# A change to a kernel

A Trainium2 kernel in Tile. Each change is traced through the code before it is run; then its result is given, and at the end why.

## The inputs

From the reference program:

~~~python
D_MODEL = 1024
BATCH = 1
SEQ = 512
DEPTH = 2
CHUNK = 64
Q_BLOCK = 128
N_A_LAYERS = DEPTH // 2
N_B_LAYERS = DEPTH - N_A_LAYERS
SSM_GROUP = 16
SSM_GROUPS = D_MODEL // SSM_GROUP
SSM_STATE = 64
DT_MIN = 0.001
DT_MAX = 0.1
N_HEADS = 16
QK_NOPE_DIM = 64
QK_ROPE_DIM = 32
V_HEAD_DIM = 64
Q_LORA_RANK = 256
KV_LORA_RANK = 256
ROPE_THETA = 10000.0
ATTN_SCALE = 1.0 / math.sqrt(QK_NOPE_DIM + QK_ROPE_DIM)
D_FF = ((8 * D_MODEL + 3 * 256 - 1) // (3 * 256)) * 256
EPS = 1e-6
kernel_name = "yoco_s5_mla_adaln_encoder"
~~~

The reference program's inputs, by name, type and shape:

~~~text
x: float32 [1, 512, 1024]
c: float32 [1, 1024]
positions: int32 [1, 512]
ada_w: float32 [2, 1024, 6144]
ada_b: float32 [2, 6144]
norm1_g: float32 [2, 1024]
norm2_g: float32 [2, 1024]
ffn_w_gate: float32 [2, 1024, 2816]
ffn_w_up: float32 [2, 1024, 2816]
ffn_w_down: float32 [2, 2816, 1024]
s5_lam_re: float32 [1, 64, 64]
s5_lam_im: float32 [1, 64, 64]
s5_log_dt: float32 [1, 64]
s5_b_re: float32 [1, 64, 64, 16]
s5_b_im: float32 [1, 64, 64, 16]
s5_c_re: float32 [1, 64, 16, 64]
s5_c_im: float32 [1, 64, 16, 64]
s5_d: float32 [1, 1024]
s5_w_glu: float32 [1, 1024, 1024]
s5_b_glu: float32 [1, 1024]
kv_ada_w: float32 [1024, 2048]
kv_ada_b: float32 [2048]
kv_norm_g: float32 [1024]
w_kv_a: float32 [1024, 288]
kv_a_norm_g: float32 [256]
w_kv_b: float32 [256, 2048]
k_nope_norm_g: float32 [64]
k_rope_norm_g: float32 [32]
mla_w_dq: float32 [1, 1024, 256]
mla_q_norm_g: float32 [1, 256]
mla_w_uq: float32 [1, 256, 1536]
mla_q_nope_norm_g: float32 [1, 64]
mla_q_rope_norm_g: float32 [1, 32]
mla_w_o: float32 [1, 1024, 1024]
~~~

## The kernel

This version passes the check below. Parts that the changes do not touch are left out, as marked.

~~~python
import heapq
import itertools
from contextlib import ExitStack
import numpy as np
import concourse.bass as bass
import concourse.tile as tile
from concourse import mybir
from concourse.masks import make_identity
F32 = mybir.dt.float32
F32R = mybir.dt.float32r
I32 = mybir.dt.int32
AF = mybir.ActivationFunctionType
ALU = mybir.AluOpType
AX = mybir.AxisListType
P = 128
D = 1024
S = 512
F = 2816
KT = D // P
FT = F // P
H = 16
NOPE = 64
ROPE = 32
VD = 64
QK = NOPE + ROPE
EPS = 1e-6
SCALE = float(np.float32(1.0 / np.sqrt(QK)))
MAGIC = 12582912.0
NEG = -1e30
SIN_C = [1.0, -1.66666666e-01, 8.33333188e-03, -1.98409588e-04, 2.75255616e-06, -2.38893151e-08]
COS_C = [1.0, -0.5, 4.16666651e-02, -1.38888676e-03, 2.47998825e-05, -2.71811842e-07]
EXP_C = [1.0, 0.5, 1.66666667e-01, 4.16666667e-02, 8.33333333e-03, 1.38888889e-03, 1.98412698e-04]
ARENA = 128
class Scratch:
    def __init__(self, trunk, kb):
        self.trunk, self.kb, self.tiles = trunk, kb, {}
    def tile(self, shape, dt, tag, name=None):
        if tag not in self.tiles:
            self.tiles[tag] = self.trunk.at(self.kb, shape, dt)
            self.kb += -(-4 * int(np.prod(shape[1:])) // 32) / 32
        return self.tiles[tag]
class Trunk:
    def __init__(self, ctx, tc, io, out, dbg=None):
# ... lines 44 to 51 left out
        self.const = ctx.enter_context(tc.tile_pool(name="const", bufs=1))
        self.ring = ctx.enter_context(tc.tile_pool(name="ring", bufs=3))
        self.tmp = ctx.enter_context(tc.tile_pool(name="tmp", bufs=2))
        self.psum = None
        self.banks(ps=2, pb=2, tb=3, ac=1)
        self.xT = self.const.tile([P, KT, S], F32, tag="xT", name="xT")
        self.ctx = ctx
    def name(self, s):
        self.n += 1
        return f"{s}_{self.n}"
    def banks(self, **split):
        if self.psum:
            self.psum.__exit__(None, None, None)
        self.split_ = split
        self.psum = self.tc.tile_pool(name=self.name("psum"), bufs=1, space=bass.MemoryType.PSUM, reuse_waits="tile")
        self.psum_ = self.psum.__enter__()
    def traced(self):
        return self.nc.cur_bb.bb.instructions[-1]
    def in_order(self, fn, *args):
        traced = self.nc.cur_bb.bb.instructions
        n = len(traced)
        with self.tc.issue_after(self.queued) if self.queued else ExitStack():
            fn(*args)
        mine = [i for i in traced[n:] if i.engine == self.ident_mm.engine]
        self.queued = mine[-1] if mine else self.queued
    def ps(self, tag="ps"):
        return self.psum_.tile([P, 512], F32, tag=tag, name=self.name(tag), bufs=self.split_[tag])
    def at(self, kb, shape, dt=F32):
        key = (kb, tuple(shape), str(dt))
        if key not in self.placed:
            nm = f"a{int(kb)}"
            self.placed[key] = self.nc.alloc_sbuf_tensor_at(self.name(nm), list(shape), dt,
                                                            offset=self.base + int(kb * 1024)).ap()
        return self.placed[key]
    def tiles(self, kb, n, dt=F32R):
        return [self.at(kb + 2 * k, [P, S], dt) for k in range(n)]
    def tick(self, us):
        self.clock += us
        while self.due and self.due[0][0] <= self.clock:
            heapq.heappop(self.due)[2]()
    def later(self, us, fn):
        heapq.heappush(self.due, (self.clock + us, next(self.order), fn))
    def chain(self, steps):
        left = list(steps)
        def go():
            left.pop(0)[1]()
            if left:
                self.later(left[0][0], go)
        self.later(left[0][0], go)
        return left
    def settle(self, left, n=0):
        while len(left) > n:
            self.clock = max(self.clock, self.due[0][0])
            heapq.heappop(self.due)[2]()
    def transpose(self, out, in_, ident):
        self.nc.tensor.transpose(out=out, in_=in_, identity=ident)
        self.tick(0.107)
    def cst(self, shape, dt=F32, name="c"):
        nm = self.name(name)
        return self.const.tile(shape, dt, tag=nm, name=nm)
    def dump(self, key, ap):
        if key in self.dbg:
            self.nc.sync.dma_start(out=self.dbg[key], in_=ap)
    def mul(self, eng, out, a, b):
        return eng.tensor_tensor(out=out, in0=a, in1=b, op=ALU.mult)
    def add(self, eng, out, a, b):
        eng.tensor_tensor(out=out, in0=a, in1=b, op=ALU.add)
    def sub(self, eng, out, a, b):
        eng.tensor_tensor(out=out, in0=a, in1=b, op=ALU.subtract)
    def poly(self, eng, out, x, coefs):
        eng.tensor_scalar(out=out, in0=x, scalar1=coefs[-1], scalar2=None, op0=ALU.mult)
        for c in reversed(coefs[1:-1]):
            eng.scalar_tensor_tensor(out=out, in0=out, scalar=c, in1=x, op0=ALU.add, op1=ALU.mult)
        eng.tensor_scalar(out=out, in0=out, scalar1=coefs[0], scalar2=None, op0=ALU.add)
    def expm1(self, pool, x, n, want_exp=True):
        v = self.nc.vector
        it = iter(range(9))
        t = lambda dt=F32: pool.tile([P, n], dt, tag=f"e{next(it)}", name=self.name("e"))
# ... lines 130 to 143 left out
    def sincos(self, pool, ang, n):
        v = self.nc.vector
        it = iter(range(9))
        t = lambda: pool.tile([P, n], F32, tag=f"sc{next(it)}", name=self.name("t"))
# ... lines 148 to 163 left out
    def rsqrt(self, pool, ss, n, inv_d, tag):
        v = self.nc.vector
        var = pool.tile([P, n], F32, tag=tag + "v", name=self.name("var"))
        sh = pool.tile([P, n], I32, tag=tag + "s", name=self.name("sh"))
        y = pool.tile([P, n], I32, tag=tag + "y", name=self.name("y"))
        t = pool.tile([P, n], F32, tag=tag + "t", name=self.name("t"))
# ... lines 170 to 200 left out
    def vectors(self, pool):
        nc, io = self.nc, self.io
        rows = pool.tile([P, P], F32, tag="rows_a", name="rows_a")
        at = 0
        for key, n in (("norm1_g", 16), ("norm2_g", 16), ("kv_norm_g", 8), ("s5_b_glu", 8), ("kv_a_norm_g", 2), ("mla_q_norm_g", 2)):
            ap = io[key]
            src = ap.rearrange("(r p) -> r p", p=P) if len(ap.shape) == 1 else ap.rearrange("l (r p) -> (l r) p", p=P)
            nc.scalar.dma_start(out=rows[at:at + n], in_=src)
            at += n
        rows_b = pool.tile([P, P], F32, tag="rows_b", name="rows_b")
# ... lines 211 to 222 left out
    def ada_rows(self, jobs, place):
        nc, v = self.nc, self.nc.vector
        tiles, self.put_off = {}, []
        def load(n, k):
            src, col0, _ = jobs[n]
            tiles[n, k] = place(n, k)
            nc.sync.dma_start(out=tiles[n, k], in_=src[k * P:(k + 1) * P, col0:col0 + 1024])
        def pair(n, i):
            if i == 0:
                self.rows_acc = self.ps("ac")
            ks = (2 * i, 2 * i + 1)
            ws = [tiles.pop((n, k)) for k in ks]
            last = None
            for j in (3, 2, 1, 0):
                with self.after(last):
                    last = nc.tensor.matmul(self.rows_acc[32 * j:32 * j + 32], lhsT=self.csil[:, ks[j // 2]:ks[j // 2] + 1].to_broadcast([P, 32]),
                                            rhs=ws[j // 2][:, j % 2 * 512:j % 2 * 512 + 512], start=(i == 0), stop=(i == 3)).ins
        def close(at):
            row = self.tmp.tile([P, 512], F32, tag="t1", name=self.name("adrow"))
# ... lines 242 to 253 left out
        steps = []
        for n, (_, _, at) in enumerate(jobs):
            steps += [lambda n=n, i=i: pair(n, i) for i in range(4)]
            steps.append(lambda at=at: close(at))
        return load, steps
    def ada_jobs(self, jobs, w, new, ahead=3):
        nc, v = self.nc, self.nc.vector
        loads = [(src[k * P:(k + 1) * P, col0:col0 + n * P], n) for src, col0, at, n in jobs for k in range(KT)]
        tiles, ends = [], []
        def load():
            if loads:
                src, n = loads.pop(0)
                tiles.append(w(n))
                nc.sync.dma_start(out=tiles[-1], in_=src)
        def product(at, n, k):
            x = tiles.pop(0)
            if k == 0:
                self.acc_ = new(n)
            acc = self.acc_
            if k == 0:
                v.tensor_scalar(out=acc, in0=x, scalar1=self.csil[:, 0:1], scalar2=None, op0=ALU.mult)
            else:
                v.scalar_tensor_tensor(out=acc, in0=x, scalar=self.csil[:, k:k + 1], in1=acc, op0=ALU.mult, op1=ALU.add)
            load()
            if k == KT - 1:
                for a in range(0, n, 4):
                    t = self.tmp.tile([P, 16, 32], F32, tag="t1", name=self.name("at"))
                    v.transpose(out=t.rearrange("a b c -> a (b c)"), in_=acc[:, a * P:(a + 4) * P])
                    if not ends:
                        self.part_ = self.const.tile([P, 8, 4], F32, tag="part", name=self.name("part"), bufs=2)
                    o = at + a - (ends[0] if ends else at)
                    v.tensor_reduce(out=self.part_[:, o:o + 4].rearrange("a m b -> a (m b)"), in_=t, axis=AX.X, op=ALU.add)
                    ends.append(at + a)
                if len(ends) == 2:
                    self.later(3.0, flush)
        def flush():
            if not ends:
                return
            lo, n = ends[0], 4 * len(ends)
            ends.clear()
            pt = self.ps("st")[:, 0:n]
            with self.tc.issue_after(self.last_mm):
                for b in range(4):
                    nc.tensor.matmul(pt[32 * b:32 * b + 32], lhsT=self.fold, rhs=self.part_[:, 0:n, b], start=True, stop=True)
            self.add(v, self.mod[:, lo:lo + n], pt, self.adab[:, lo:lo + n])
        for _ in range(ahead):
            yield load
        for _, _, at, n in jobs:
            for k in range(KT):
                yield lambda at=at, n=n, k=k: product(at, n, k)
        yield flush
    def turned(self, x, half, t, u):
        g = self.nc.gpsimd
        both = lambda a: a.unsqueeze(1).to_broadcast([P, 2, 32])
        self.mul(g, t, x, x)
        self.add(g, u, t[:, 0], t[:, 1])
        self.mul(g, u, u, half)
        self.sub(g, u, half, u)
        self.mul(g, t, x, both(u))
        self.add(g, x, x, t)
    def powers(self, eng, x, t):
        eng.memset(x[:, 0, 0], 1.0)
        eng.memset(x[:, 0, 1], 0.0)
        for lo in (1, 2, 4):
            n = [P, lo, 2, 32]
            a = lambda i: x[:, lo:lo + 1, i:i + 1].to_broadcast(n)
            b, y = x[:, 1:1 + lo], x[:, 1 + lo:1 + 2 * lo]
            t1, t2 = (i[:, 0:lo] for i in t)
            self.mul(eng, t1, a(0), b)
            self.mul(eng, t2, a(1), b)
            self.sub(eng, y[:, :, 0], t1[:, :, 0], t2[:, :, 1])
            self.add(eng, y[:, :, 1], t1[:, :, 1], t2[:, :, 0])
    def s5(self, ada):
# ... lines 327 to 329 left out
        with ExitStack() as es:
            sp = es.enter_context(tc.tile_pool(name="s5c", bufs=1))
            early = Scratch(self, W0 + 24)
            wait = lambda ins: tc.issue_after(ins.ins)
            t32 = lambda nm: early.tile([P, 32], F32, tag=nm)
            lam = early.tile([96, P], F32, tag="lam", name="lam")
            nc.sync.dma_start(out=lam[0:32].rearrange("a (b n) -> a b n", b=2),
                              in_=io["s5_lam_re"].rearrange("o (b a) n -> a (o b) n", b=2))
            nc.sync.dma_start(out=lam[32:64].rearrange("a (b n) -> a b n", b=2),
                              in_=io["s5_lam_im"].rearrange("o (b a) n -> a (o b) n", b=2))
            ldt = sp.tile([96, 2], F32, tag="ldt", name="ldt")
            nc.sync.dma_start(out=ldt[64:96], in_=io["s5_log_dt"].rearrange("o (b a) -> a (o b)", b=2))
            braw = self.at(U0, [32, 2, 2, 1024])
            nc.sync.dma_start(out=braw[:, 0], in_=io["s5_b_re"].rearrange("o (b a) n p -> a (o b) (n p)", b=2))
            nc.sync.dma_start(out=braw[:, 1], in_=io["s5_b_im"].rearrange("o (b a) n p -> a (o b) (n p)", b=2))
            craw = self.at(V0, [P, 2, 2, 4, 64])
            for i, key in enumerate(("s5_c_re", "s5_c_im")):
                nc.sync.dma_start(out=craw[:, i], in_=io[key].rearrange("o (b t a) p n -> (o a p) b t n", b=2, t=4))
            xj = self.at(X0, [P, 8, 512])
            xv = io["x"].rearrange("o (c j) (h f) -> h (o c) j f", j=8, h=2)
            for h in range(2):
                nc.sync.dma_start(out=xj[h * 64:(h + 1) * 64], in_=xv[h])
            def place(n, k):
                if k % 4 < 3 and (n > 1 or k < 4):
                    return self.ring.tile([P, 1024], F32, tag="raw", name=self.name("adaw"), bufs=3)
                if k % 4 == 3 and (n > 1 or k < 4):
                    return sp.tile([P, 1024], F32, tag="adaw", name=self.name("adaw"))
                return self.at(V0 + 28 if k == 7 else V0 + 12 + 4 * (k - 4), [P, 1024])
            parts = len(ada)
            load, ada = self.ada_rows(ada, place)
            loads = iter([(n, k) for n in range(parts) for k in range(KT)])
            fetch = lambda n=1: [load(*x) for x in itertools.islice(loads, n)]
            ada = iter(ada)
            count = itertools.count()
            def step(n=1):
                for f in itertools.islice(ada, n):
                    f()
                    part, i = divmod(next(count), 5)
                    if i < 4 and not (part == 1 and i > 1):
                        fetch(2)
# ... lines 370 to 374 left out
            lt = early.tile([P, 96], F32, tag="lt", name="lt")
# ... lines 376 to 383 left out
            def residual(ft, q):
                px = self.ps("pb")
                for j in range(4):
                    nc.tensor.transpose(out=px[:, j * P:(j + 1) * P], in_=xj[:, q * 4 + j, ft * P:(ft + 1) * P], identity=self.ident)
                dst = self.xT.rearrange("a (b f) (c q j) -> a f q b c j", b=2, q=2, j=4)[:, ft, q]
                for b in range(2):
                    nc.scalar.copy(out=dst[:, b], in_=px.rearrange("a (j b c) -> a b c j", j=4, b=2)[:, b])
# ... lines 391 to 403 left out
            pw = sp.tile([P, 9, 2, 32], F32, tag="pw", name="pw")
            pw_r, pw_i = pw[:, :, 0], pw[:, :, 1]
            pw_s, pw_d = (sp.tile([P, 9, 32], F32, tag=n, name=n) for n in ("pw_s", "pw_d"))
# ... lines 407 to 424 left out
            pt = lambda n: [early.tile([P, 4, 2, 32], F32, tag=n + i) for i in "12"]
# ... lines 426 to 448 left out
            sel = sp.tile([P, 2, 2], F32, tag="sel", name="sel")
# ... lines 450 to 454 left out
            r8 = sp.tile([P, 32], F32, tag="r8", name="r8")
# ... lines 456 to 458 left out
            rr = [sp.tile([P, 8, 64], F32, tag=f"rr{i}", name=f"rr{i}") for i in range(2)]
# ... lines 460 to 463 left out
            one, far = (sp.tile([P, 9, 2, 32], F32, tag=n, name=n) for n in ("one", "far"))
            early.kb = V0 + 24
            tmp2, gt = [early.tile([P, 2, 32], F32, tag=n) for n in ("g1", "g2")], pt("gt")
            x = one[:, 1]
            a = early.tile([P, 2, 32], F32, tag="cs")
# ... lines 469 to 479 left out
            tn = lambda n: sp.tile([P, 9, 32], F32, tag=n, name=n)
# ... lines 481 to 486 left out
            def vmap(q):
                for h in range(2):
                    gs = slice(q * 8 + h * 4, q * 8 + h * 4 + 4)
                    for i, (c, t) in enumerate(((c_s, pw_r), (c_i, pw_s), (c_r, pw_d))):
                        last = self.mul(g, vv[q][:, i, h * 4:h * 4 + 4], mat(c, gs),
                                        t[:, 0:8, gs].rearrange("a r g -> a g r").unsqueeze(3).to_broadcast(n4))
                return last
            turns = [[sp.tile([P, 8, 64], F32, tag=t, name=t) for t in ("tc", "ts")],
                     *([self.at(X0 + kb + 2 * i, [P, 8, 64]) for i in range(2)] for kb in (8, 4))]
            def tables(q):
# ... lines 497 to 502 left out
                k1, k2 = (self.tmp.tile([P, 8, 64], F32, tag="t0", name=self.name("k")) for _ in range(2))
# ... lines 504 to 517 left out
            ss = early.tile([P, 8], F32, tag="ss", name="ss")
            for r in range(8):
                junk = self.tmp.tile([P, 512], F32, tag="t1", name=self.name("junk"))
                nc.scalar.activation(out=junk, in_=xj[:, r], func=AF.Square, accum_out=ss[:, r:r + 1])
            pair = early.tile([P, P], F32, tag="pair", name="pair")
# ... lines 523 to 534 left out
            drow = early.tile([8, 4, 2, 16], F32, tag="drow", name="drow")
# ... lines 536 to 539 left out
            eye = early.tile([P, 16], F32, tag="eye", name="eye")
            v.tensor_reduce(out=eye, in_=self.ident.rearrange("k (a p) -> k p a", p=16), axis=AX.X, op=ALU.add)
            dsk = sp.tile([P, 8, 16], F32, tag="dsk", name="dsk")
# ... lines 543 to 545 left out
            dp = es.enter_context(tc.tile_pool(name="s5d", bufs=1, space=bass.MemoryType.DRAM))
            kk = [self.at(X0 + 2 * i, [P, 2, 15, 16]) for i in range(2)]
            tt = [sp.tile([P, 8, 2, 8, 16], F32, tag="tt", name="tt")] + [self.at(W0 + 8 * q, [P, 8, 2, 8, 16]) for q in range(1, 4)]
            def kernels(q):
# ... lines 550 to 561 left out
                kd = dp.tile([8, 2, 16, 15, 16], F32, tag=f"kd{q}", name=f"kd{q}")
# ... lines 563 to 570 left out
            for q in range(8):
# ... lines 572 to 581 left out
                for i in range(2):
# ... lines 583 to 586 left out
                    copied = nc.scalar.copy(out=ww[q // 2][:, i, here].rearrange("a g n -> a (g n)"), in_=pq)
                with wait(done), tc.issue_after(mapped):
                    if q in (0, 2, 3, 4, 5, 6):
                        step()
                with wait(copied):
                    nc.scalar.activation(out=xn[:, :, 7 - q], in_=xj[:, q].rearrange("a (g p) -> a g p", p=16), func=AF.Copy,
                                         scale=rs[:, q:q + 1])
                with wait(done), wait(copied):
                    residual(q // 2, q % 2)
            with wait(turn):
# ... lines 597 to 599 left out
            mc = sp.tile([P, 2, 8], F32, tag="mc", name="mc")
# ... lines 601 to 606 left out
            sgu = sp.tile([P, 2, 32, 2], F32, tag="sgu", name="sgu")
# ... lines 608 to 629 left out
            def sums(q):
                zs[q] = [self.ps("zz") for _ in range(2)]
                for i in range(2):
                    for j in range(8):
                        for b in range(2):
                            nc.tensor.matmul(zs[q][i][b * 64:(b + 1) * 64, j * 64:(j + 1) * 64], lhsT=ww[q][:, i, j, b * 64:(b + 1) * 64],
                                             rhs=u[:, q * 8 + j, b], start=True, stop=True)
                nc.scalar.copy(out=rr[q % 2][:, :, 1:64], in_=r8[:, q * 8:q * 8 + 8].unsqueeze(2).to_broadcast([P, 8, 63]))
            def turned(q, back):
                z_r, z_i = (t.rearrange("a (g c) -> a g c", c=64) for t in zs[q])
                tc_, ts_ = turns[q % 3]
                m = [self.tmp.tile([P, 8, 64], F32, tag="t1", name=self.name("m")) for _ in range(2)]
# ... lines 642 to 656 left out
            def scan(q):
                for t in zs[q]:
                    v.tensor_tensor_scan(out=t, data0=rr[q % 2].rearrange("a g c -> a (g c)"), data1=t, initial=0.0,
                                         op0=ALU.mult, op1=ALU.add)
            py = {}
            def intra(q):
                py[q] = self.ps("ad")
                for j in range(4):
                    gp = q * 4 + j
                    for b in range(2):
                        nc.tensor.matmul(py[q][b * 64:(b + 1) * 64, j * P:(j + 1) * P], lhsT=u[:, gp, b],
                                         rhs=tt[q // 2][:, gp % 8, b].rearrange("a i p -> a (i p)"), start=(j == 0), stop=False)
# ... lines 669 to 691 left out
            def behind(fn, q):
                nonlocal turn
                with wait(turn):
                    turn = fn(q)
# ... lines 696 to 761 left out
            do(inter, 7)
            assert next(ada, None) is None
            self.dump("u", u)
            self.dump("gel", gel)
    def wsplit(self, shape, src, dst=None):
        nc = self.nc
        raw = self.ring.tile(shape, F32, tag="raw", name=self.name("raw"), bufs=3)
        wh, wl = dst or [self.wring.tile(shape, F32R, tag=t, name=self.name(t)) for t in ("wh", "wl")]
        self.last_raw = nc.sync.dma_start(out=raw, in_=src).ins
        flat = lambda t: t.rearrange("a k m -> a (k m)")
        nc.scalar.copy(out=flat(wh), in_=flat(raw))
        self.sub(self.low, flat(wl), flat(raw), flat(wh).bitcast(F32))
        return wh, wl
    def wblock(self, w, k0, nk, m0, mw=P, dst=None):
        return self.wsplit([P, nk, mw], w[k0 * P:(k0 + nk) * P, m0:m0 + mw].rearrange("(k p) m -> p k m", p=P), dst)
    def mm3(self, out, lhs, rhs, start, stop):
        mm = self.nc.tensor.matmul
        mm(out, lhsT=lhs[0], rhs=rhs[0], start=start, stop=False)
        mm(out, lhsT=lhs[0], rhs=rhs[1], start=False, stop=False)
        self.last_mm = mm(out, lhsT=lhs[1], rhs=rhs[0], start=False, stop=stop).ins
        self.tick(3 * max(0.107, rhs[0].shape[-1] * 0.000422))
    def split(self, hi, lo, src):
        self.nc.scalar.copy(out=hi, in_=src)
        self.nc.vector.tensor_tensor(out=lo, in0=src, in1=hi.bitcast(F32), op=ALU.subtract)
    def product(self, out, blocks, act, sl):
        at, n = 0, sum(b[0].shape[1] for b in blocks)
        for wh, wl in blocks:
            for k in range(wh.shape[1]):
                hi, lo = act(at)
                self.mm3(out, (wh[:, k], wl[:, k]), (hi[:, sl], lo[:, sl]), at == 0, at == n - 1)
                at += 1
    HALVES = (slice(0, 256), slice(256, 512))
    ALL = slice(0, 512)
    def square(self, m, sl):
        nc = self.nc
        n = sl.stop - sl.start
        if m == 0:
            if sl.start == 0:
                self.sums = self.tmp.tile([P, S], F32, tag="sums", name=self.name("sums"), bufs=1)
            nc.scalar.activation(out=self.sums[:, sl], in_=self.xT[:, m, sl], func=AF.Square)
            return
        sq = self.tmp.tile([P, n], F32, tag="t1", name=self.name("sq"))
        nc.scalar.activation(out=sq, in_=self.xT[:, m, sl], func=AF.Square)
        self.add(nc.vector, self.sums[:, sl], self.sums[:, sl], sq)
    def norm(self, sl, parts):
# ... lines 807 to 810 left out
        def rms():
            st["ps"] = self.ps("st")
            pt = st["ps"][:, 256:256 + n]
            for t in range(n):
                o = sl.start + t * P
                nc.tensor.matmul(pt[:, t:t + 1], lhsT=self.sums[:, o:o + P], rhs=self.ones[:, 0:1], start=True, stop=True)
            r = self.rsqrt(self.tmp, pt, n, 1.0 / D, "st")
            st["diag"] = self.tmp.tile([P, n, P], F32, tag="diag", name=self.name("diag"), bufs=1)
            for t in range(n):
                nc.vector.tensor_scalar(out=st["diag"][:, t], in0=self.ident, scalar1=r[:, t:t + 1], scalar2=None, op0=ALU.mult)
        def spread():
            st["rb"] = st["ps"][:, 0:w]
            nc.tensor.matmul(st["rb"], lhsT=self.ones, rhs=st["diag"].rearrange("a t p -> a (t p)"), start=True, stop=True)
        return self.chain([(1.7, rms), (3.1, spread)] + [(0.3 if i == 0 else 0.68, lambda f=f: f(st["rb"])) for i, f in enumerate(parts)])
    def gain(self, g, scale):
        t = self.cst([P, 8], name="sg")
        self.nc.vector.scalar_tensor_tensor(out=t, in0=scale, scalar=1.0, in1=g, op0=ALU.add, op1=ALU.mult)
        return t
    def modulate(self, sg, shift, hi, lo, sl):
        nc, v = self.nc, self.nc.vector
        def part(k, rb):
            t = self.tmp.tile([P, sl.stop - sl.start], F32, tag="t0", name=self.name("xs"))
            v.scalar_tensor_tensor(out=t, in0=self.xT[:, k, sl], scalar=sg[:, k:k + 1], in1=rb, op0=ALU.mult, op1=ALU.mult)
            nc.scalar.activation(out=hi[k][:, sl], in_=t, func=AF.Identity, bias=shift[:, k:k + 1])
            self.last_mod = v.scalar_tensor_tensor(out=lo[k][:, sl], in0=t, scalar=shift[:, k:k + 1], in1=hi[k][:, sl].bitcast(F32),
                                                   op0=ALU.add, op1=ALU.subtract).ins
        return [lambda rb, k=k: part(k, rb) for k in range(KT)]
    def residual(self, m, src, gate, sl):
        self.nc.vector.scalar_tensor_tensor(out=self.xT[:, m, sl], in0=src, scalar=gate[:, m:m + 1], in1=self.xT[:, m, sl],
                                            op0=ALU.mult, op1=ALU.add)
    def outputs(self, blocks, act, done, tail, between):
        for m in range(KT - tail):
            pt = self.ps()
            self.product(pt, blocks(m), act, self.ALL)
            done(m, pt, self.ALL)
        last = [(m, self.ps()) for m in range(KT - tail, KT)]
        for h, sl in enumerate(self.HALVES):
            for m, pt in last:
                self.product(pt[:, sl], blocks(m), act, sl)
                done(m, pt[:, sl], sl)
            between(h)
    def spread_out(self, steps, start, every, gate):
        steps = iter(steps)
        def one():
            step = next(steps, None)
            if step:
                with ExitStack() as es:
                    for ins in gate():
                        es.enter_context(self.tc.issue_after(ins))
                    step()
            return step
        def more():
            if one():
                self.later(every, more)
        def rest():
            while one():
                pass
        self.later(start, more)
        return rest
    def glu(self, between):
        nc = self.nc
        hi, lo = self.tiles(0, KT), self.tiles(16, KT)
        order = [0, 4, 1, 5, 2, 6, 3, 7]
        with self.tc.issue_after(self.s5_last.ins):
# ... lines 875 to 877 left out
        def done(m, pt, sl):
            t = self.tmp.tile([P, sl.stop - sl.start], F32, tag="t0", name=self.name("sg"))
            nc.scalar.activation(out=t, in_=pt, func=AF.Sigmoid, bias=self.bglu[:, m:m + 1])
            nc.vector.tensor_tensor(out=t, in0=t, in1=self.gel[:, m, sl], op=ALU.mult)
            self.residual(m, t, gate, sl)
            self.square(m, sl)
        def blocks(m):
            dst = [self.at(32 + 8 * m + 4 * i, [P, KT, P], F32R) for i in range(2)] if m < 2 else None
            return [self.wblock(self.io["s5_w_glu"][0], 0, KT, m * P, P, dst)]
        self.outputs(blocks, lambda k: (hi[k], lo[k]), done, 6, between)
    PLACES = ((48, 64, 0, 80), (0, 16, 32, 76))
    def ffn_in(self, l):
        o = l * 48
        hi, lo = (self.tiles(kb, KT) for kb in self.PLACES[l][0:2])
        sg = []
        def part(h):
            if not sg:
                sg.append(self.gain(self.n2g[:, l * 8:(l + 1) * 8], self.mod[:, o + 32:o + 40]))
            sl = self.HALVES[h]
            self.norms[h] = self.norm(sl, self.modulate(sg[0], self.mod[:, o + 24:o + 32], hi, lo, sl))
        return part
    def spare(self, l, i):
        return [self.at((32, 104)[l] + 8 * i + 4 * j, [P, KT, P], F32R) for j in range(2)]
    def ffn(self, l, done, between, extra=()):
        nc, io = self.nc, self.io
        hi, lo, ah, al = (self.tiles(kb, n) for kb, n in zip(self.PLACES[l], (KT, KT, FT, FT)))
        act = lambda k: (hi[k], lo[k])
        rest = self.spread_out(extra, 34.0, 1.8, lambda: (self.last_raw, self.last_mod))
        def after(h):
            if h == 0:
                rest()
            between(h)
        first = range(3)
        for ms in [first] + [(m,) for m in range(len(first), FT)]:
            m0 = ms[0]
            bl = [[self.wblock(io[w][l], 0, KT, m * P, P, self.spare(l, i) if m == 2 else None)
                   for i, w in enumerate(("ffn_w_gate", "ffn_w_up"))] for m in ms]
            pp = [[self.ps(), self.ps()] for m in ms]
            for h, sl in enumerate(self.HALVES if m0 == 0 else (self.ALL,)):
                if m0 == 0:
                    self.settle(self.norms[h])
                for i in range(len(ms)):
                    for b, pt in zip(bl[i], pp[i]):
                        self.product(pt[:, sl], [b], act, sl)
            for i, m in enumerate(ms):
                t = self.tmp.tile([P, S], F32, tag="t0", name=self.name("si"))
                nc.scalar.activation(out=t, in_=pp[i][0], func=AF.Silu)
                nc.vector.tensor_tensor(out=t, in0=t, in1=pp[i][1], op=ALU.mult)
                self.split(ah[m], al[m], t)
        blocks = lambda m: [self.wblock(io["ffn_w_down"][l], k0, nk, m * P) for k0, nk in ((0, 8), (8, 8), (16, 6))]
        gate = self.mod[:, l * 48 + 40:l * 48 + 48]
        def fin(m, pt, sl):
            self.residual(m, pt, gate, sl)
            done(m, sl)
        self.outputs(blocks, lambda k: (ah[k], al[k]), fin, 2 if l else 3, after)
    def emit_out(self, m, sl):
        self.later(1.5, lambda: self.emit(m, sl))
    def emit(self, m, sl):
        nc = self.nc
        pt = self.ps("st")
        w = sl.stop - sl.start
        with self.tc.issue_after(self.last_mm):
            for t in range(w // P):
                nc.tensor.transpose(out=pt[:, t * P:(t + 1) * P], in_=self.xT[:, m, sl.start + t * P:sl.start + (t + 1) * P],
                                    identity=self.ident)
        o = self.tmp.tile([P, w // P, P], F32, tag="t1", name=self.name("o"))
        nc.scalar.copy(out=o.rearrange("a t p -> a (t p)"), in_=pt[:, 0:w])
        nc.sync.dma_start(out=self.out[0, sl, m * P:(m + 1) * P].rearrange("(t p) f -> p t f", p=P), in_=o)
    def rope_tables(self, pool):
        nc, io, v = self.nc, self.io, self.nc.vector
        pi = pool.tile([4, P], I32, tag="pi", name="pi")
        nc.sync.dma_start(out=pi, in_=io["positions"].rearrange("o (t p) -> (o t) p", p=P))
        rows = pool.tile([4, P], F32, tag="rows", name="rows")
        v.tensor_copy(out=rows, in_=pi)
        pt = self.ps("st")
        self.transpose(pt[:, 0:4], rows, self.ident[0:4, 0:4])
        pf = pool.tile([P, 4], F32, tag="pf", name="pf")
        v.tensor_copy(out=pf, in_=pt[:, 0:4])
        inv = (np.float32(1.0) / (np.float32(10000.0) ** (np.arange(0, ROPE, 2, dtype=np.float32) / np.float32(ROPE)))).astype(np.float32)
        it = pool.tile([P, 16], F32, tag="inv", name="inv")
        for j in range(16):
            v.memset(it[:, j:j + 1], float(inv[j]))
        ang = pool.tile([P, 4, 16], F32, tag="rang", name="rang")
# ... lines 961 to 963 left out
    def rope_gains(self, pool, g, cs):
        gb = pool.tile([P, ROPE], F32, tag=self.name("rg"), name=self.name("rg"))
        self.nc.sync.dma_start(out=gb, in_=g.partition_broadcast(P))
        out = []
        for i, j in ((0, 0), (1, 1), (1, 0), (0, 1)):
            t = self.cst([P, 4, 16], name="rt")
            self.mul(self.nc.vector, t, cs[i], gb[:, j * 16:(j + 1) * 16].unsqueeze(1).to_broadcast([P, 4, 16]))
            out.append(t)
        return out
    def rotate(self, eng, tabs, x, y, nh, ts=slice(0, 4)):
        n = [P, ts.stop - ts.start, nh, 16]
        x1, x2 = x[..., 0:16], x[..., 16:32]
        y1, y2 = y[..., 0:16], y[..., 16:32]
        a, b, c, e = (t[:, ts].unsqueeze(2).to_broadcast(n) for t in tabs)
        ro = self.tmp.tile([P, 2, *n[1:]], F32, tag="sums", name=self.name("ro"), bufs=1)
        t1, t2 = ro[:, 0], ro[:, 1]
        for y_, p, q, op in ((y1, a, b, self.sub), (y2, c, e, self.add)):
            self.mul(eng, t1, x1, p)
            self.mul(eng, t2, x2, q)
            op(eng, y_, t1, t2)
    def mla_setup(self):
        nc, io, v = self.nc, self.io, self.nc.vector
        pool = Scratch(self, 120)
        cs = self.rope_tables(pool)
        self.k_tabs = self.rope_gains(pool, io["k_rope_norm_g"], cs)
        self.q_tabs = self.rope_gains(pool, io["mla_q_rope_norm_g"][0], cs)
        self.gk, self.gq = self.cst([QK, 1], name="gk"), self.cst([QK, 1], name="gq")
        for t, key in ((self.gk, io["k_nope_norm_g"]), (self.gq, io["mla_q_nope_norm_g"][0])):
            v.memset(t, 1.0)
            nc.sync.dma_start(out=t[0:NOPE], in_=key.unsqueeze(1))
        v.tensor_scalar(out=self.gq, in0=self.gq, scalar1=-SCALE, scalar2=None, op0=ALU.mult)
    OT = [(64 + 4 * i, 66 + 4 * i) for i in range(4)] + [(120, 122), (124, 126), (80, 82), (84, 86)]
    def mla_in(self):
        nc, io, v = self.nc, self.io, self.nc.vector
        sm = self.sm = self.ctx.enter_context(self.tc.tile_pool(name="mla_s", bufs=1))
        xh, xl = self.tiles(48, KT), self.tiles(64, KT)
        self.ckvT = [self.at(80 + 4 * i, [P, 2, S], F32R) for i in range(2)]
        self.qaT = [self.at(88 + 4 * i, [P, 2, S], F32R) for i in range(2)]
        raws = (self.at(32, [P, 4, 288]), self.at(37, [P, 4, 256]))
        bias = (self.at(41, [P, 288]), self.at(42.125, [P, 256]))
        self.krope = sm.tile([P, 4, 1, ROPE], F32, tag="krope", name="krope")
        ss = sm.tile([P, 3, 4], F32, tag="ss_l", name="ss_l")
        sgs, ws, r1 = [], {}, {}
        def tile_done(m, sl):
            self.square(m, sl)
            self.split(xh[m][:, sl], xl[m][:, sl], self.xT[:, m, sl])
        def weights(i):
            src, width = ((io["w_kv_a"], 288), (io["mla_w_dq"][0], 256))[i]
            shift = self.mod[:, (96, 48)[i]:]
            acc = self.tmp.tile([P, width], F32, tag="t0", name=self.name("acc"))
            ws[i] = []
            for k0, n, dst in (((0, 3, None), (3, 3, None), (6, 2, None)), ((0, 3, [self.at(kb, [P, 3, 256], F32R) for kb in (44, 124)]),
                                                                            (3, 3, None), (6, 2, None)))[i]:
                raw = self.ring.tile([P, n, width], F32, tag="raw", name=self.name("raw"), bufs=3)
                wh, wl = dst or [self.wring.tile([P, n, width], F32R, tag=t, name=self.name(t)) for t in ("wh", "wl")]
                nc.sync.dma_start(out=raw, in_=src[k0 * P:(k0 + n) * P].rearrange("(k p) m -> p k m", p=P))
                for j in range(n):
                    k = k0 + j
# ... lines 1022 to 1024 left out
                    if k == 0:
                        v.tensor_scalar(out=acc, in0=raw[:, j], scalar1=shift[:, 0:1], scalar2=None, op0=ALU.mult)
                    else:
                        v.scalar_tensor_tensor(out=acc, in0=raw[:, j], scalar=shift[:, k:k + 1], in1=acc, op0=ALU.mult, op1=ALU.add)
                    ws[i].append((wh[:, j], wl[:, j]))
            return acc
        def add_up(i, acc):
            width = acc.shape[1]
            pt = self.ps("st")[:, 0:width]
            nc.tensor.matmul(pt, lhsT=self.ones, rhs=acc, start=True, stop=True)
            nc.scalar.copy(out=bias[i], in_=pt)
        def rms(h):
            pt = self.ps("st")[:, 0:2]
            for t in range(2):
                o = (2 * h + t) * P
                nc.tensor.matmul(pt[:, t:t + 1], lhsT=self.sums[:, o:o + P], rhs=self.ones[:, 0:1], start=True, stop=True)
            r1[h] = self.rsqrt(self.tmp, pt, 2, 1.0 / D, "st")
        def latent(i, t):
            width = (288, 256)[i]
            pt = self.ps()[:, 0:width]
            cols = slice(t * P, (t + 1) * P)
            for k, w in enumerate(ws[i]):
                self.mm3(pt, (xh[k][:, cols], xl[k][:, cols]), w, k == 0, k == KT - 1)
            return pt
        def normed(i, t, pt):
            raw = raws[i][:, t]
            v.scalar_tensor_tensor(out=raw, in0=pt, scalar=r1[t // 2][:, t % 2:t % 2 + 1], in1=bias[i], op0=ALU.mult, op1=ALU.add)
            junk = self.tmp.tile([P, 288], F32, tag="t1", name=self.name("junk"))
            nc.scalar.activation(out=junk[:, 0:256], in_=raw[:, 0:256], func=AF.Square, accum_out=ss[:, i, t:t + 1])
            if i == 0:
                nc.scalar.activation(out=junk[:, 256:288], in_=raw[:, 256:288], func=AF.Square, accum_out=ss[:, 2, t:t + 1])
        def turn(i, h):
            dst, g = ((self.ckvT, self.kvag), (self.qaT, self.qg))[i]
            pt = self.ps()
            for f in range(2):
                for t in range(2):
                    self.transpose(pt[:, (2 * f + t) * P:(2 * f + t + 1) * P], raws[i][:, 2 * h + t, f * P:(f + 1) * P], self.ident)
            for f in range(2):
                hi = dst[0][:, f, h * 256:(h + 1) * 256]
                src = pt[:, f * 256:(f + 1) * 256]
                nc.scalar.activation(out=hi, in_=src, func=AF.Copy, scale=g[:, f:f + 1])
                v.scalar_tensor_tensor(out=dst[1][:, f, h * 256:(h + 1) * 256], in0=src, scalar=g[:, f:f + 1], in1=hi.bitcast(F32),
                                       op0=ALU.mult, op1=ALU.subtract)
        def half(h):
            if not h:
                sgs.extend((self.gain(self.kvg, self.mod[:, 104:112]), self.gain(self.n1g[:, 8:16], self.mod[:, 56:64])))
                self.later(1.7, lambda: rms(0))
            else:
                accs[1] = weights(1)
                accs[0] = weights(0)
        accs = {}
        def latents():
            self.eps = [sm.tile([P, 4], F32, tag=t, name=t) for t in ("eps_k", "eps_q")]
# ... lines 1078 to 1104 left out
    def mla(self, done, between):
# ... lines 1106 to 1113 left out
        def mask(i, *c):
            for j in range(2):
                nc.scalar.activation(out=rows[QK:QK + 4, :, i, 0, :, j], func=AF.Copy, scale=c[j],
                                     in_=self.ident[QK:QK + 4, QK:QK + 4].unsqueeze(1).unsqueeze(3).to_broadcast([4, 4, 4, 64]))
# ... lines 1118 to 1126 left out
        rot = self.tmp.tile([P, 4, 4, ROPE], F32, tag="t0", name=self.name("rot"))
# ... lines 1128 to 1134 left out
        rest = [self.project_k(0, t, (self.normed, self.at(44 + t, [P, 4, NOPE]))) for t in range(4)]
# ... lines 1136 to 1141 left out
        warm = self.sm.tile([P, 4], F32, tag="warm", name="warm")
# ... lines 1143 to 1167 left out
        def fin(m, pt, sl):
            self.residual(m, pt, gate, sl)
            done(m, sl)
        self.banks(ps=6, st=2)
        self.outputs(lambda m: [self.wblock(io["mla_w_o"][0], 0, KT, m * P)], lambda k: (oT[0][k], oT[1][k]), fin, 6, between)
    def fill(self, q, h):
        g = self.nc.gpsimd
        if q > 3:
            return
        if h == 0:
# ... lines 1178 to 1181 left out
            rot = self.tmp.tile([P, 4, 4, ROPE], F32, tag="t0", name=self.name("rot"))
# ... lines 1183 to 1191 left out
    def project(self, q, kv=None, uq=None):
        io = self.io
        self.low = self.nc.gpsimd
        self.wq = self.wblock(io["mla_w_uq"][0], 0, 2, q * 384, 384, uq)
        self.wkv = self.wblock(io["w_kv_b"], 0, 2, q * 512, 512, kv)
        self.low = self.nc.vector
        self.hss = self.sm.tile([P, 3, 4, 4], F32, tag="hss", name=self.name("hss"), bufs=2)
    def after(self, ins):
        return self.tc.issue_after(ins) if ins else ExitStack()
    def project_k(self, q, t, first=None):
# ... lines 1202 to 1207 left out
        behind, sk = first or (None, self.tmp.tile([P, 4, NOPE], F32, tag="t1", name=self.name("sk")))
# ... lines 1209 to 1212 left out
        vh, vl = (x[:, t].rearrange("a r (s c) -> a r s c", c=64)[:, :, 0:3:2] for x in self.vals[q % 2])
        src = pk.rearrange("a (r s c) -> a r s c", r=2, s=2)[:, :, :, NOPE:P]
        r = self.rk[:, t:t + 1]
        nc.scalar.activation(out=vh, in_=src, func=AF.Copy, scale=r)
        def rest():
            for i in range(2):
                v.scalar_tensor_tensor(out=vl[:, i], in0=src[:, i], scalar=r, in1=vh[:, i].bitcast(F32), op0=ALU.mult, op1=ALU.subtract)
        return rest if first else rest()
    def project_q(self, q, t):
        nc, v = self.nc, self.nc.vector
        ts = slice(t * P, (t + 1) * P)
        pq = self.ps()[:, 0:384]
        for k in range(2):
            self.mm3(pq, (self.qaT[0][:, k, ts], self.qaT[1][:, k, ts]), (self.wq[0][:, k], self.wq[1][:, k]), k == 0, k == 1)
        sq = self.tmp.tile([P, 4, QK], F32, tag="t1", name=self.name("sq"))
        nc.scalar.activation(out=sq.rearrange("a h c -> a (h c)"), in_=pq, func=AF.Square)
        nc.scalar.copy(out=self.qtm[:, t].rearrange("a h c -> a (h c)"), in_=pq)
        v.tensor_reduce(out=self.hss[:, 1, t], in_=sq[:, :, 0:NOPE], axis=AX.X, op=ALU.add)
        v.tensor_reduce(out=self.hss[:, 2, t], in_=sq[:, :, NOPE:QK], axis=AX.X, op=ALU.add)
    def mean(self, var, ss, eps, n):
        self.nc.vector.scalar_tensor_tensor(out=var.rearrange("a (t h) -> a t h", h=4), in0=ss, scalar=1.0 / n,
                                            in1=eps.unsqueeze(2).to_broadcast([P, 4, 4]), op0=ALU.mult, op1=ALU.add)
    def norm_k(self, eng):
        r = self.rsqrt(self.sm, lambda var: self.mean(var, self.hss[:, 0], self.eps[0], NOPE), 16, None, "hk")
        kn = self.ktm.rearrange("a t h c -> a (t h) c")[:, :, 0:NOPE]
        self.normed = self.mul(eng, kn, kn, r.unsqueeze(2).to_broadcast([P, 16, NOPE])).ins
    def rotate_q(self, rot, ts=slice(0, 4)):
        self.rotate(self.nc.gpsimd, self.q_tabs, self.qtm[:, ts, :, NOPE:QK], rot[:, ts], 4, ts)
    def norm_q(self, eng, rot):
        v, g = self.nc.vector, self.nc.gpsimd
        qtm, ss = self.qtm, self.hss
        def var(t):
            for i, n in enumerate((NOPE, ROPE)):
                self.mean(t[:, 16 * i:16 * i + 16], ss[:, 1 + i], self.eps[1], n)
        r = self.rsqrt(self.sm, var, 32, None, "hq")
        q4 = qtm.rearrange("a t h c -> a (t h) c")
        rb = lambda o, c: r[:, o:o + 16].unsqueeze(2).to_broadcast([P, 16, c])
        self.normed = self.mul(eng, q4[:, :, 0:NOPE], q4[:, :, 0:NOPE], rb(0, NOPE)).ins
        return self.mul(g, q4[:, :, NOPE:QK], rot.rearrange("a t h c -> a (t h) c"), rb(16, ROPE))
    def turn(self, h, i, behind=None):
        nc, v = self.nc, self.nc.vector
        src, g = ((self.ktm, self.gk), (self.qtm, self.gq))[i]
        pt = self.ps()
        for t in range(4):
            self.transpose(pt[0:QK, t * P:(t + 1) * P], src[:, t, h], self.ident)
        hi, lo = self.heads[h][i]
        self.last_turn = nc.scalar.activation(out=hi[0:QK], in_=pt[0:QK], func=AF.Copy, scale=g)
        with self.after(behind):
            v.scalar_tensor_tensor(out=lo, in0=pt[0:QK], scalar=g, in1=hi[0:QK].bitcast(F32), op0=ALU.mult, op1=ALU.subtract)
    OFF = (0, 128, 384, 768)
    def scores(self, h, n):
# ... lines 1264 to 1266 left out
        mn, su = (self.sm.tile([P, 4], F32, tag=t, name=self.name(t), bufs=3) for t in ("mn", "su"))
# ... lines 1268 to 1280 left out
    def scale(self, p, su):
        rc = self.sm.tile([P, 4], F32, tag="rc", name=self.name("rc"), bufs=3)
        self.nc.vector.reciprocal(out=rc, in_=su)
        for t in range(4):
            w = (t + 1) * P
            x = p[:, self.OFF[t]:self.OFF[t] + w]
            if t == 3:
                self.nc.scalar.activation(out=x, in_=x, func=AF.Copy, scale=rc[:, t:t + 1])
            else:
                self.nc.vector.tensor_scalar(out=x, in0=x, scalar1=rc[:, t:t + 1], scalar2=None, op0=ALU.mult)
    PIECES = ((0,), (1,), (2, 3))
# ... lines 1292 to 1304 left out
    def weigh(self, n, po, pieces, oT):
        (vh, vl), hh = self.vals[n // 4 % 2], n % 2
        cols = slice(hh * 64, hh * 64 + P)
        for kts, (hi, lo) in zip(self.PIECES, pieces):
            a = 0
            for k in kts:
                w = (4 - k) * P
                self.mm3(po[:, k * P:S], (vh[:, k, n % 4 // 2, cols], vl[:, k, n % 4 // 2, cols]), (hi[:, a:a + w], lo[:, a:a + w]),
                         hh == 0 and k == 0, hh == 1 and k == 3)
                a += w
        if hh:
            self.split(oT[0][n // 2], oT[1][n // 2], po)
    def run(self):
        io, v, g = self.io, self.nc.vector, self.nc.gpsimd
        self.setup()
        a0, a1, kv = io["ada_w"][0], io["ada_w"][1], io["kv_ada_w"]
        first = [(a0, at * P, at) for at in (0, 8, 16, 24, 32)]
        halves = lambda src, col, at, n: [(src, (col + 4 * i) * P, at + 4 * i, 4) for i in range(n)]
        later = halves(a0, 40, 40, 2) + halves(kv, 0, 96, 4) + halves(a1, 0, 48, 10)
        self.s5(first)
        self.banks(ps=6, st=2)
        self.wring = self.ctx.enter_context(self.tc.tile_pool(name="wring", bufs=4, reuse_waits="tile"))
        self.glu(self.ffn_in(0))
        self.dump("x1", self.xT)
        mla_part = []
        tile_done, half = self.mla_in()
        buf, acc = itertools.cycle((124, 126)), itertools.cycle((44, 46))
        jobs = self.ada_jobs(later, lambda n: self.at(next(buf), [P, n * P]), lambda n: self.at(next(acc), [P, n * P]), 2)
        self.ffn(0, tile_done, half, itertools.chain([self.mla_setup], jobs))
        self.dump("x2", self.xT)
        self.mla(self.square, self.ffn_in(1))
        self.dump("x3", self.xT)
        buf, acc = itertools.cycle((120, 122)), itertools.cycle((124, 126))
        jobs = self.ada_jobs(halves(a1, 40, 88, 2), lambda n: self.at(next(buf), [P, n * P]), lambda n: self.at(next(acc), [P, n * P]), 2)
        self.ffn(1, self.emit_out, lambda h: None, jobs)
        self.tick(2.0)
        self.psum.__exit__(None, None, None)
_INS = ["x", "c", "positions", "ada_w", "ada_b", "norm1_g", "norm2_g", "ffn_w_gate", "ffn_w_up", "ffn_w_down",
        "s5_lam_re", "s5_lam_im", "s5_log_dt", "s5_b_re", "s5_b_im", "s5_c_re", "s5_c_im", "s5_d", "s5_w_glu", "s5_b_glu",
        "kv_ada_w", "kv_ada_b", "kv_norm_g", "w_kv_a", "kv_a_norm_g", "w_kv_b", "k_nope_norm_g", "k_rope_norm_g",
        "mla_w_dq", "mla_q_norm_g", "mla_w_uq", "mla_q_nope_norm_g", "mla_q_rope_norm_g", "mla_w_o"]
def kernel(**inputs):
    import concourse.bacc as bacc
    from concourse.bass_utils import run_bass_kernel_spmd
    nc = bacc.Bacc("TRN2", target_bir_lowering=False, num_devices=1)
    arrays, io = {}, {}
    for name in _INS:
        a = np.ascontiguousarray(inputs[name])
        arrays[f"in_{name}"] = a
        io[name] = nc.dram_tensor(f"in_{name}", a.shape, mybir.dt.from_np(a.dtype), kind="ExternalInput").ap()
    out = nc.dram_tensor("out_x", (1, S, D), F32, kind="ExternalOutput").ap()
# ... lines 1356 to 1361 left out
~~~

## The check

Each version is built for the chip and then run in the instruction-level simulator with its race detector on. The run must end, and the outputs must be finite and agree with the reference within bounds. A version can fail by a data race, a semaphore race, a deadlock, NaN or inf, wrong values, a read of memory that it has not written, or a refusal by the build. The simulator fills memory that was never written with NaN and refuses most reads of bytes that still belong to an earlier tile. Tile gives a tile its slot at its first write; tiles of one tag take their slots in the order in which the code first writes them, while other ready work may be reordered; a deadlock over slots is found when the kernel is built. The race detector takes semaphore waits and drains, with what follows from them, as order. Queue order serves between TensorE's matmuls and transposes, except in the row-tile case below; on another engine it does not order a compute instruction's write after an earlier compute instruction's read, whatever the distance. It also counts as data races, when nothing orders them, two engines on one PSUM bank and 32-partition quadrant, reads included; two matmuls from different row tiles of one tiling mode into one bank and quadrant; and two Pool instructions in which different Q7 cores both read or both write the same 16 partitions, the cores being counted from each operand's start partition. A wait on an engine's compute instruction covers its earlier compute instructions. Most reads of SBUF or PSUM bytes last written under another tensor's name are refused, padding included.

## Change 1, to the kernel above

~~~diff
--- before.py
+++ after.py
@@ -264,8 +264,9 @@
             if loads:
                 src, n = loads.pop(0)
                 tiles.append(w(n))
-                nc.sync.dma_start(out=tiles[-1], in_=src)
+                nc.scalar.dma_start(out=tiles[-1], in_=src)
         def product(at, n, k):
+            load()
             x = tiles.pop(0)
             if k == 0:
                 self.acc_ = new(n)
@@ -274,7 +275,6 @@
                 v.tensor_scalar(out=acc, in0=x, scalar1=self.csil[:, 0:1], scalar2=None, op0=ALU.mult)
             else:
                 v.scalar_tensor_tensor(out=acc, in0=x, scalar=self.csil[:, k:k + 1], in1=acc, op0=ALU.mult, op1=ALU.add)
-            load()
             if k == KT - 1:
                 for a in range(0, n, 4):
                     t = self.tmp.tile([P, 16, 32], F32, tag="t1", name=self.name("at"))
@@ -898,11 +898,11 @@
         return part
     def spare(self, l, i):
         return [self.at((32, 104)[l] + 8 * i + 4 * j, [P, KT, P], F32R) for j in range(2)]
-    def ffn(self, l, done, between, extra=()):
+    def ffn(self, l, done, between, extra=(), start=10.0, every=1.5):
         nc, io = self.nc, self.io
         hi, lo, ah, al = (self.tiles(kb, n) for kb, n in zip(self.PLACES[l], (KT, KT, FT, FT)))
         act = lambda k: (hi[k], lo[k])
-        rest = self.spread_out(extra, 34.0, 1.8, lambda: (self.last_raw, self.last_mod))
+        rest = self.spread_out(extra, start, every, lambda: (self.last_mod,))
         def after(h):
             if h == 0:
                 rest()
@@ -1328,15 +1328,15 @@
         self.dump("x1", self.xT)
         mla_part = []
         tile_done, half = self.mla_in()
-        buf, acc = itertools.cycle((124, 126)), itertools.cycle((44, 46))
-        jobs = self.ada_jobs(later, lambda n: self.at(next(buf), [P, n * P]), lambda n: self.at(next(acc), [P, n * P]), 2)
+        buf, acc = itertools.cycle((124, 126, 116, 118)), itertools.cycle((120, 122))
+        jobs = self.ada_jobs(later, lambda n: self.at(next(buf), [P, n * P]), lambda n: self.at(next(acc), [P, n * P]), 3)
         self.ffn(0, tile_done, half, itertools.chain([self.mla_setup], jobs))
         self.dump("x2", self.xT)
         self.mla(self.square, self.ffn_in(1))
         self.dump("x3", self.xT)
-        buf, acc = itertools.cycle((120, 122)), itertools.cycle((124, 126))
-        jobs = self.ada_jobs(halves(a1, 40, 88, 2), lambda n: self.at(next(buf), [P, n * P]), lambda n: self.at(next(acc), [P, n * P]), 2)
-        self.ffn(1, self.emit_out, lambda h: None, jobs)
+        buf = itertools.cycle((120, 122, 124))
+        jobs = self.ada_jobs(halves(a1, 40, 88, 2), lambda n: self.at(next(buf), [P, n * P]), lambda n: self.at(126, [P, n * P]), 2)
+        self.ffn(1, self.emit_out, lambda h: None, jobs, 34.0, 5.0)
         self.tick(2.0)
         self.psum.__exit__(None, None, None)
 _INS = ["x", "c", "positions", "ada_w", "ada_b", "norm1_g", "norm2_g", "ffn_w_gate", "ffn_w_up", "ffn_w_down",
~~~

### Trace

1. The diff, hunk by hunk.
 - `ada_jobs.load`: the DMA moves from `nc.sync` to `nc.scalar`.
 - `ada_jobs.product`: `load()` moves from after the multiply to before `tiles.pop(0)`, so one more tile is outstanding.
 - `ffn`: new arguments `start=10.0, every=1.5` replace 34.0 and 1.8; the gate drops `self.last_raw`.
 - `run`, first FFN: buffers become the cycle (124, 126, 116, 118), accumulators (120, 122) instead of (44, 46), ahead 3 instead of 2.
 - `run`, second FFN: buffers (120, 122, 124), accumulator always 126, ahead 2, start 34.0, every 5.0.

2. `nc.scalar.dma_start(out=tiles[-1], in_=src)`: is it legal? It is a plain HBM to SBUF copy, F32 to F32, no cast. The Trainium skill's DMA page allows plain loads from the ACT queue as hardware-generated DMAs. `nc.scalar.dma_start` already appears in `vectors`. It is legal.

3. Load moved forward: are there enough buffers? First FFN: three `load` steps, then product 0 loads tile 3 before popping tile 0. Outstanding: 4; buffers: 4. Load 4 is issued at product 1 and goes to 124, after product 0 was traced as its reader. Second FFN: 2 ahead plus 1 gives 3, buffers 3. Last trip: `if loads:` is false, so nothing is loaded. The rotation itself holds.

4. Size of one buffer. Every job has n = 4, so `self.at(next(buf), [P, n * P])` is [128, 512] F32, 2 KiB. Range 116..118 is one slot, 118..120 the next, then 120 and 122 for the accumulators, 124 and 126. The end is 128 = ARENA. No overrun.

5. Who else uses 116 to 124 KiB in the first FFN? `PLACES[0]` is (48, 64, 0, 80): hi 48..64, lo 64..80, `ah` 22 tiles at 0..44, `al` 22 tiles at 80..124, from `self.tiles(kb, n)` with `kb + 2 * k`. So `al[18]` is at 116, `al[19]` at 118, `al[20]` at 120, `al[21]` at 122. Both the two new buffers and the two new accumulators lie on `al`. The old places 124, 126, 44, 46 lay outside `ah` and `al`. Question: are the jobs over before `al[18]` is written?

6. When `al[18]` is written, on the trace clock, from the start of `ffn`. `mm3` ticks `3 * max(0.107, 512 * 0.000422)` = 0.648 for full width and 0.324 for half width. Each m has 16 `mm3` calls: 10.37. The first three m's run in halves: 3 × 16 × 2 × 0.324 = 31.1, the same as 3 × 10.37. `settle(self.norms[h])` might advance the clock. A norm chain takes 1.7 + 3.1 + 0.3 + 7 × 0.68 = 9.86. The glu tail half and the first FFN half each last 48 × 0.324 = 15.6, so both chains are already finished on the printed steps. The split `self.split(ah[m], al[m], t)` for m = 18 is therefore traced at about 19 × 10.37 = 197, for 19 at 207, for 20 at 218, for 21 at 228.

7. How many steps there are. `later` has 2 + 4 + 10 = 16 jobs, each 8 products: 128. With `mla_setup`, 3 loads and the last `flush` there are 133 steps. Step 0 is `mla_setup`, steps 1 to 3 the loads, product j is step 4 + j.

8. When they are traced. Ideal spacing: step s at 10 + 1.5 s, so the last is at 208, already after 197. In fact `self.later(every, more)` adds 1.5 to the clock at the pop, and pops only happen at ticks. With ticks of 0.324 the spacing is 5 ticks, 1.62; with 0.648 it is 3 ticks, 1.94.
 - Start: the first tick at or after 10 is about 10.05.
 - By 31.1 about step 13.
 - At 197: 13 + 166 / 1.944, about step 98, which is product 94.
 - The last step would be near 262, past the end of the up and gate loop at 228.

 The extra 0.107 tick from the transpose in `rope_tables` shifts this by at most about a step.

9. Trip at the boundary. Load index i goes to (124, 126, 116, 118)[i mod 4]. Index 94 goes to 116, 98 to 116, 102 to 116, and so on to 126. Product 95 issues load 98 at about 199, after the split wrote `al[18]` at 197. Even with the ideal spacing, product 120 is at 196, and load 126 (126 mod 4 = 2) is issued at product 123, at about 200. So on either count at least one DMA into 116 follows the write of `al[18]`, and nothing rewrites `al[18]` after it.

10. Are these one tensor or two? `at` keys on `(kb, tuple(shape), str(dt))`. `al[18]` is `(116, (128, 512), F32R)`; the buffer is `(116, (128, 512), F32)`. The dtypes differ, so the names differ while the bytes are the same.

11. The reader. `self.outputs(blocks, lambda k: (ah[k], al[k]), fin, 3, after)` starts at about 228. For m = 0, `product` runs k = 0..21 and at k = 18 `mm3` reads `rhs[1]`, that is `al[18]`. The bytes at 116 were last written by the DMA of an `ada_w` tile under the F32 name. Such a read is refused. `rest()` is called only in `after(0)`, after the five full m's and half of the tail, so it does not force the jobs to finish earlier.

12. The opposite direction also breaks. Around 197 a loaded tile may be waiting in 116: index 94 is popped near step 98. At 218 the split for m = 20 writes `al[20]` at 120, an accumulator. Accumulators change per job, at k = 0. At 218 the step is near 109, product 105, job 13 (products 104 to 111), acc index 13 mod 2 = 1, at 122. At 228, about step 114, product 110 of job 13, the split for m = 21 writes `al[21]` at 122. The next `scalar_tensor_tensor` reads `in1=acc` at 122 under the F32 name: refused again. This depends on the exact phase; step 11 does not.

13. Could this be a race instead? The overlapping accesses come from arena tensors, and the kernel reuses these addresses throughout (glu's `hi` at 0 and then `ah` at 0). Tile tracks accesses, so the DMA is made to wait for the split's write and the matmul for the DMA. The order is then enforced and wrong, not absent.

14. Remaining places. `mla_setup` uses `Scratch(self, 120)`, now at 10 instead of 34; it is traced before the loads, and `al[20]` is written at 218. `self.last_mod` exists from `modulate`. Dropping `last_raw` removes only a scheduling edge. Second FFN: `PLACES[1]` is (0, 16, 32, 76), `ah` 32..76, `al` 76..120, so 120, 122, 124 and 126 are free. Its single accumulator is read by `v.transpose` before the next job's first write in trace order. `mla_in` and `rope_tables` are partly left out; the verdict does not rest on them.

15. Weighing. Buffers, queue and second FFN close. The first FFN places job buffers over `al[18..21]` while about a quarter of the jobs are still to come by the trace clock. The order of writes is fixed at trace time, so it is certain on any schedule: a read meets bytes written under another name, in an accumulator or buffer or, at latest, in the down projection's read of `al[18]`. The simulator should refuse that read before any output is compared; if it did not, the values would be wrong. Forecast: a refused read of another tensor's data.

Verdict before the run: it reads memory that it has not written, or goes out of bounds (chance of passing: 3 in 100).

### Result

The version read memory that it had not written, or went out of bounds.

~~~text
RuntimeError: Attempt to read data for sbuf tensor a122_500_2997 (id: 398) accessed memory that's potentially conflicting with
  - a122_426_2519 (line 83, 
~~~

## Trying a fix

Step 12 found it: `a122_500_2997` is likely the F32 accumulator at 122 and `a122_426_2519` likely `al[21]`, though the message is cut. Steps 5 to 9 cover the same slip at 116, 118 and 120; ending every job before `al[18]` is written mends all four places.

~~~diff
--- before.py
+++ after.py
@@ -899,5 +899,5 @@
     def spare(self, l, i):
         return [self.at((32, 104)[l] + 8 * i + 4 * j, [P, KT, P], F32R) for j in range(2)]
-    def ffn(self, l, done, between, extra=(), start=10.0, every=1.5):
+    def ffn(self, l, done, between, extra=(), start=10.0, every=1.25):
         nc, io = self.nc, self.io
         hi, lo, ah, al = (self.tiles(kb, n) for kb, n in zip(self.PLACES[l], (KT, KT, FT, FT)))
~~~

An interval of 1.25 rounds up to 1.296 with either tick, so step 132 is traced near 181 and the last product near 180, before `al[18]` at 197. The four buffers, the accumulators and the early start stay, and 44 to 48 remain with `spare`. The second FFN passes its own 5.0. What remains is a fault hidden so far: the denser steps, or `mla_setup` traced at 10 beside the second norm chain. Chance of passing: 77 in 100.

The patched version passed the check.

The run confirms that the build and the check accept jobs that end by about 181; the patched version was not run on a chip. The patch cures the fault: each job's last use now precedes the overlapping `al` write. It adds no order and gives up only the interval of 1.5, while the early start and deeper rotation stay. The bytes are still shared, so more steps or a wider interval could bring the fault back; the `buf` and `acc` places could be mended instead.

## Why change 1 failed

The rule that decides the case is the check's: most reads of SBUF or PSUM bytes last written under another tensor's name are refused. `at` keys on dtype, so an F32 job tile and an F32R tile of `al` are two names on the same bytes. Before the change, 44, 46, 124 and 126 lay outside both `ah` and `al`, and the start at 34.0 came after the first three m's, whose `spare` weights lie at 32 to 48.

A chip would be harmed: the accumulator would continue from activation data. This follows from the code; not run.

The trace in hindsight. The forecast was right. Step 5 decided it by laying the cycles over `al`, and step 12 reached the pair that the message likely names. Recounted, 13 + 197 / 1.944 gives step 114, product 110, which agrees. Step 11's read of `al[18]` was ranked the surer failure, but the run stopped on a tensor at 122, so that read remains not run. The result fits step 13's view that this is not a race. The patched version kept every place and changed only the interval, and it passed, which bears out the timing count of steps 6 to 9. No step rested on left-out lines for its finding.

To carry over. When a change moves scratch tiles to new fixed offsets in a hand-placed arena, list every tile range used in that phase. Where one overlaps the scratch, check in trace order that the last use of one contents of the bytes comes before the first write of the next, whichever comes first. Here different dtypes give separate names over the same bytes.
